# A change to a kernel

A Trainium2 kernel in raw Bass for eight cores. Each change is traced through the code before it is run; then its result is given, and at the end why.

## The reference

~~~python
import jax, jax.numpy as jnp
from jax import lax
import numpy as np
D_MODEL = 1024
BATCH = 8
SEQ = 2048
DEPTH = 4
DEC_BATCH = 128
DEC_SEQ = 4
PAST_LEN = 16384
PAGE_SIZE = 128
N_MIXERS = 2
N_CONV = (DEPTH + 1) // 2
N_POOL = DEPTH // 2
CONV_W = 3
POOL_WINDOWS = (2, 4, 8, 16)
N_POOL_GROUPS = len(POOL_WINDOWS)
POOL_GROUP = D_MODEL // N_POOL_GROUPS
POOL_HIST = max(POOL_WINDOWS) - 1
D_FF = 2816
N_NORMS = 6
EPS = 1e-6
kernel_name = "macaron_conv_pool_hybrid_step"
def rmsnorm(x, g):
    xf = x.astype(jnp.float32)
    y = xf * lax.rsqrt(jnp.mean(xf * xf, axis=-1, keepdims=True) + EPS)
    return (y * g.astype(jnp.float32)).astype(x.dtype)
def swiglu(h, w_gate, w_up, w_down):
    a = jnp.einsum('bsd,df->bsf', h, w_gate)
    b = jnp.einsum('bsd,df->bsf', h, w_up)
    return jnp.einsum('bsf,fd->bsd', jax.nn.silu(a) * b, w_down)
def conv_mixer(u, hist, w_in, kernel, w_out):
    s = u.shape[1]
    bcv = jnp.einsum('bsd,de->bse', u, w_in)
    gate_b, gate_c, v = jnp.split(bcv, 3, axis=-1)
    z = gate_c * v
    zf = jnp.concatenate([hist.astype(z.dtype), z], axis=1)
    conv = sum(kernel[k] * zf[:, k:k + s] for k in range(CONV_W))
    y = jnp.einsum('bsd,de->bse', gate_b * conv, w_out)
    return y, zf[:, -(CONV_W - 1):]
def pool_mixer(u, hist, start_pos, w_group, scale):
    s = u.shape[1]
    full = jnp.concatenate([hist.astype(u.dtype), u], axis=1)
    ff = full.astype(jnp.float32)
    cs = jnp.concatenate([jnp.zeros_like(ff[:, :1]), jnp.cumsum(ff, axis=1)], axis=1)
    pos = start_pos + jnp.arange(s)
    uf = u.astype(jnp.float32)
    outs = []
    for g, w in enumerate(POOL_WINDOWS):
        sl = slice(g * POOL_GROUP, (g + 1) * POOL_GROUP)
        lo = POOL_HIST + 1
        win_sum = cs[:, lo:lo + s, sl] - cs[:, lo - w:lo - w + s, sl]
        count = jnp.minimum(pos + 1, w).astype(jnp.float32)[None, :, None]
        diff = win_sum / count - uf[:, :, sl]
        outs.append(jnp.einsum('bsc,cd->bsd', diff.astype(u.dtype), w_group[g]))
    y = jnp.concatenate(outs, axis=-1) * scale
    return y, full[:, -POOL_HIST:]
def trunk(x, conv_hist, pool_hist, start_pos, norm_gains, ffn_w_gate, ffn_w_up, ffn_w_down,
          conv_w_in, conv_kernel, conv_w_out, pool_w_group, pool_scale):
    new_conv, new_pool = [], []
    for i in range(DEPTH):
        g = norm_gains[i]
        h = rmsnorm(x, g[0])
        x = x + 0.5 * rmsnorm(swiglu(h, ffn_w_gate[i, 0], ffn_w_up[i, 0], ffn_w_down[i, 0]), g[1])
        h = rmsnorm(x, g[2])
        j = i // N_MIXERS
        if i % N_MIXERS == 0:
            m, nh = conv_mixer(h, conv_hist[j], conv_w_in[j], conv_kernel[j], conv_w_out[j])
            new_conv.append(nh)
        else:
            m, nh = pool_mixer(h, pool_hist[j], start_pos, pool_w_group[j], pool_scale[j])
            new_pool.append(nh)
        x = x + rmsnorm(m, g[3])
        h = rmsnorm(x, g[4])
        x = x + 0.5 * rmsnorm(swiglu(h, ffn_w_gate[i, 1], ffn_w_up[i, 1], ffn_w_down[i, 1]), g[5])
    return x, jnp.stack(new_conv), jnp.stack(new_pool)
def setup_inputs(seed: int = 0) -> dict:
    key = jax.random.key(seed)
    ks = jax.random.split(key, 14)
    f32 = jnp.float32
    nrm = lambda k, shape, sc: jax.random.normal(k, shape, f32) * sc
    return {
        "x_prompt": nrm(ks[0], (BATCH, SEQ, D_MODEL), 1.0),
        "x_sample": nrm(ks[1], (DEC_BATCH, DEC_SEQ, D_MODEL), 1.0),
        "state_conv": nrm(ks[2], (N_CONV, DEC_BATCH, CONV_W - 1, D_MODEL), 1.0),
        "state_pool": nrm(ks[3], (N_POOL, DEC_BATCH, POOL_HIST, D_MODEL), 1.0),
        "norm_gains": 1.0 + nrm(ks[4], (DEPTH, N_NORMS, D_MODEL), 0.1),
        "ffn_w_gate": nrm(ks[5], (DEPTH, 2, D_MODEL, D_FF), D_MODEL ** -0.5),
        "ffn_w_up": nrm(ks[6], (DEPTH, 2, D_MODEL, D_FF), D_MODEL ** -0.5),
        "ffn_w_down": nrm(ks[7], (DEPTH, 2, D_FF, D_MODEL), D_FF ** -0.5),
        "conv_w_in": nrm(ks[8], (N_CONV, D_MODEL, 3 * D_MODEL), D_MODEL ** -0.5),
        "conv_kernel": nrm(ks[9], (N_CONV, CONV_W, D_MODEL), CONV_W ** -0.5),
        "conv_w_out": nrm(ks[10], (N_CONV, D_MODEL, D_MODEL), D_MODEL ** -0.5),
        "pool_w_group": nrm(ks[11], (N_POOL, N_POOL_GROUPS, POOL_GROUP, POOL_GROUP), POOL_GROUP ** -0.5),
        "pool_scale": 1.0 + nrm(ks[12], (N_POOL, D_MODEL), 0.1),
    }
def reference(x_prompt, x_sample, state_conv, state_pool, norm_gains, ffn_w_gate, ffn_w_up,
              ffn_w_down, conv_w_in, conv_kernel, conv_w_out, pool_w_group, pool_scale):
    conv_hist_p = jnp.zeros((N_CONV, x_prompt.shape[0], CONV_W - 1, D_MODEL), x_prompt.dtype)
    pool_hist_p = jnp.zeros((N_POOL, x_prompt.shape[0], POOL_HIST, D_MODEL), x_prompt.dtype)
    y_prompt, new_conv_prompt, new_pool_prompt = trunk(
        x_prompt, conv_hist_p, pool_hist_p, 0, norm_gains, ffn_w_gate, ffn_w_up, ffn_w_down,
        conv_w_in, conv_kernel, conv_w_out, pool_w_group, pool_scale)
    y_sample, new_conv_sample, new_pool_sample = trunk(
        x_sample, state_conv, state_pool, PAST_LEN, norm_gains, ffn_w_gate, ffn_w_up, ffn_w_down,
        conv_w_in, conv_kernel, conv_w_out, pool_w_group, pool_scale)
    return (y_prompt, y_sample, new_conv_prompt, new_conv_sample, new_pool_prompt, new_pool_sample)
~~~

## The kernel

This version passes the check below. Parts that the changes do not touch are left out, as marked.

~~~python
import collections
import numpy as np
import concourse.bass as bass
import concourse.mybir as mybir
from concourse.bass_utils import run_bass_kernel_spmd
F32 = mybir.dt.float32
BF16 = mybir.dt.bfloat16
AF = mybir.ActivationFunctionType
ALU = mybir.AluOpType
D = 1024
DFF = 2816
NCH = 8
NFC = 22
SEQ = 2048
NSQ = 16
NSM = NSQ * 4
NTOK = SEQ + NSM
TS = 424
NT = 5
LAST = NT - 1
NPL = SEQ - LAST * TS
HIST = 15
SW = NSQ * 19
RING = 8
SLOTW = 3072
NBIG = 7
NRS = 3
EPS = 1e-6
N_CORES = 8
N_LAYERS = 4
N_SLOTS = 4 * 44 + 2 * 11 + 2 * 1
TW = NCH * TS
TABLE_NS = 1283.0
LOAD_NS = 11000.0
def mm_ns(w):
    return 2.4 + w / 2.4
def dve_ns(n):
    return 160.0 + n / 0.96
def act_ns(n):
    return 172.0 + n / 1.2
def pool_ns(n):
    return 154.0 + 2.27 * n
class Prog:
    def __init__(self, nc):
        self.nc = nc
        self.eng = {}
        for name in ("pe", "act", "dve", "pool", "sp"):
            self.eng[name] = dict(sem=nc.alloc_semaphore("s_" + name), count=0, waited={}, ops=[])
        self.lastw = {}
        self.readers = {}
        self.dma_cnt = {}
        self.final_tokens = {}
        self.free = {n: 0.0 for n in self.eng}
        self.est_w = collections.defaultdict(float)
        self.est_r = collections.defaultdict(float)
        self.table = "silu"
    def dma_sem(self, name):
        s = self.nc.alloc_semaphore(name)
        self.dma_cnt[s.num] = 0
        return s
    def ready(self, reads, writes):
        t = 0.0
        for r in reads:
            t = max(t, self.est_w[r])
        for w in writes:
            t = max(t, self.est_w[w], self.est_r[w])
        return t
    def op(self, eng, fn, reads=(), writes=(), cost=500.0, dma_sem=None, final=False, table=None):
        e = self.eng[eng]
        deps = {}
        def add(tok):
            if tok is None:
                return
            k = tok[0].num
            if k not in deps or deps[k][1] < tok[1]:
                deps[k] = tok
        for r in reads:
            add(self.lastw.get(r))
        for w in writes:
            add(self.lastw.get(w))
            for tok in self.readers.get(w, {}).values():
                add(tok)
        waits = []
        for k, (sem, val) in deps.items():
            if eng == "pe" and sem is e["sem"]:
                continue
            if e["waited"].get(k, 0) >= val:
                continue
            e["waited"][k] = val
            waits.append((sem, val))
        if dma_sem is not None:
            self.dma_cnt[dma_sem.num] += 16
            tok = (dma_sem, self.dma_cnt[dma_sem.num])
            inc = (dma_sem, 16)
        else:
            e["count"] += 1
            tok = (e["sem"], e["count"])
            inc = (e["sem"], 1)
        e["ops"].append((waits, fn, inc))
        start = max(self.free[eng], self.ready(reads, writes))
        if table is not None and table != self.table:
            self.table = table
            start = max(self.free[eng] + TABLE_NS, start)
        if dma_sem is not None:
            self.free[eng] = start + 60.0
        else:
            self.free[eng] = start + cost
        end = start + cost + 60.0
        for r in reads:
            self.readers.setdefault(r, {})[tok[0].num] = tok
            self.est_r[r] = max(self.est_r[r], end)
        for w in writes:
            self.lastw[w] = tok
            self.readers[w] = {}
            self.est_w[w] = end
            self.est_r[w] = 0.0
        if final:
            self.final_tokens[tok[0].num] = tok
        return tok
    def emit(self):
# ... lines 121 to 123 left out
            def __init__(self, h):
                self._h = h
                self._pend = None
            def __getattr__(self, name):
                attr = getattr(self._h, name)
                if not callable(attr):
                    return attr
                def g(*a, **k):
                    ins = attr(*a, **k)
                    if self._pend is not None and hasattr(ins, "_wait_ge"):
                        s_, v_ = self._pend
                        self._pend = None
                        ins._wait_ge(s_, v_)
                    return ins
                return g
        def replay(name, h):
            px = FirstWait(h)
            for waits, fn, inc in self.eng[name]["ops"]:
                for s, v in waits[:-1]:
                    h.wait_ge(s, v)
                px._pend = waits[-1] if waits else None
                ins = fn(px)
                assert px._pend is None
                ins.then_inc(inc[0], inc[1])
        with nc.Block() as block:
            @block.tensor
            def _(h):
                replay("pe", h)
            @block.scalar
            def _(h):
                replay("act", h)
            @block.vector
            def _(h):
                replay("dve", h)
            @block.gpsimd
            def _(h):
                replay("pool", h)
            @block.sync
            def _(h):
                replay("sp", h)
                for s, v in finals:
                    h.wait_ge(s, v)
class Chain:
    def __init__(self):
        self.items = collections.deque()
    def op(self, eng, fn, reads=(), writes=(), **kw):
        self.items.append(("ops", [(eng, fn, list(reads), list(writes), kw)]))
    def group(self, ops):
        self.items.append(("ops", ops))
    def mark(self, m):
        self.items.append(("mark", m))
    def need(self, m):
        self.items.append(("need", m))
    def call(self, fn):
        self.items.append(("call", fn))
    def take(self, box):
        self.items.append(("take", box))
class Sched:
    SLACK = {"pe": 0.0, "act": 1200.0, "dve": 2200.0, "pool": 3000.0, "sp": 4000.0}
    AHEAD = {"pe": -300.0, "act": 300.0, "dve": 300.0, "pool": 600.0, "sp": 6000.0}
    def __init__(self, P):
        self.P = P
        self.chains = []
        self.done = set()
        self.floor = 0.0
        self.free_slots = None
    def now(self):
        return max(self.P.free["pe"], self.floor)
    def step(self, ch, forced):
        P = self.P
        kind, what = ch.items[0]
        if kind == "mark":
            self.done.add(what)
        elif kind == "need":
            if what not in self.done:
                return False
        elif kind == "call":
            what()
        else:
            if not forced:
                eng, fn, reads, writes, kw = what[0]
                now = self.now()
                if P.ready(reads, writes) > now + self.AHEAD[eng]:
                    return False
                if eng != "pe" and P.free[eng] > now + self.SLACK[eng]:
                    return False
            for eng, fn, reads, writes, kw in what:
                P.op(eng, fn, reads, writes, **kw)
        ch.items.popleft()
        return True
    def pump(self):
        for ch in self.chains:
            while ch.items and self.step(ch, False):
                pass
        self.chains = [c for c in self.chains if c.items]
    def force(self):
        for ch in self.chains:
            if not ch.items:
                continue
            kind, what = ch.items[0]
            if (kind == "need" and what not in self.done) or (kind == "take" and not self.free_slots):
                continue
            self.floor = max(self.floor, self.start_of(ch))
            assert self.step(ch, True)
            self.pump()
            return
        assert False, [c.items[0] for c in self.chains if c.items]
    def require(self, marker):
        self.pump()
        while marker not in self.done:
            self.force()
    def flush(self):
        self.pump()
        while self.chains:
            self.force()
def build_program():
    nc = bass.Bass("TRN2", target_bir_lowering=False)
    P = Prog(nc)
    S = Sched(P)
    x_in = nc.dram_tensor("x_in", [NT, 128, TW], F32, kind="ExternalInput").ap()
    sconv = nc.dram_tensor("sconv", [2, 128, NCH * NSQ * 2], F32, kind="ExternalInput").ap()
    spool = nc.dram_tensor("spool", [2, 128, NCH * SW], F32, kind="ExternalInput").ap()
    sold = nc.dram_tensor("sold", [2, NSQ, HIST, D], F32, kind="ExternalInput").ap()
    wstream = nc.dram_tensor("wstream", [N_SLOTS, 128, SLOTW], F32, kind="ExternalInput").ap()
    params_d = nc.dram_tensor("params", [128, 256], F32, kind="ExternalInput").ap()
    y_o = nc.dram_tensor("y_o", [NT, 128, TW], F32, kind="ExternalOutput").ap()
    cs_p = nc.dram_tensor("cs_p", [2, 128, NCH * 2], F32, kind="ExternalOutput").ap()
    cs_s = nc.dram_tensor("cs_s", [2, 128, NCH * NSQ * 2], F32, kind="ExternalOutput").ap()
    ps_p = nc.dram_tensor("ps_p", [2, 128, NCH * HIST], F32, kind="ExternalOutput").ap()
    ps_n = nc.dram_tensor("ps_n", [2, 128, NCH * NSM], F32, kind="ExternalOutput").ap()
    ps_old = nc.dram_tensor("ps_old", [2, NSQ, HIST - 4, D], F32, kind="ExternalOutput").ap()
    xd = nc.dram_tensor("xd", [NT, 128, TW], F32, kind="Internal").ap()
    hT = nc.alloc_sbuf_tensor("hT", [128, NT, NCH, TS], BF16)
    acc = nc.alloc_sbuf_tensor("acc", [128, NBIG, TW], F32)
    accb = acc.bitcast(BF16).reshape([128, NBIG, 2, NCH, TS])
    acc4 = acc.reshape([128, NBIG, NCH, TS])
    ring = nc.alloc_sbuf_tensor("ring", [128, RING, SLOTW], BF16)
    gt = nc.alloc_sbuf_tensor("gt", [128, 2, 4, TS], BF16)
    sa = nc.alloc_sbuf_tensor("sa", [128, 2, TS], F32)
    rs = nc.alloc_sbuf_tensor("rs", [128, NRS, TS], F32)
    params = nc.alloc_sbuf_tensor("params_sb", [128, 256], F32)
    ones_bf = nc.alloc_sbuf_tensor("ones_bf", [128, 128], BF16)
    epst = nc.alloc_sbuf_tensor("epst", [128, 2], F32)
    ZW = 2 + NPL + NSQ * 6
    zfw = nc.alloc_sbuf_tensor("zf", [128, 2 * ZW], F32)
    zf = [zfw[:, i * ZW:(i + 1) * ZW] for i in range(2)]
    tb = nc.alloc_sbuf_tensor("tb", [128, 2, TS], F32)
    zc = nc.alloc_sbuf_tensor("zc", [128, NCH, 2], F32)
    chist = nc.alloc_sbuf_tensor("chist", [128, NCH, NSQ * 2], F32)
    poolh = nc.alloc_sbuf_tensor("poolh", [128, NCH, HIST], F32)
    pw = nc.alloc_sbuf_tensor("pw", [128, 2048], BF16)
    samp = nc.alloc_sbuf_tensor("samp", [128, NCH * NSM], F32)
    psamp = samp[:, :].rearrange("p (c k) -> p c k", c=NCH)
    csamp = samp[:, 0:NCH * NSQ * 2].rearrange("p (c k) -> p c k", c=NCH)
    invc = nc.alloc_sbuf_tensor("invc", [128, 4, 16], F32)
    tmpf = nc.alloc_sbuf_tensor("tmpf", [128, 2, 16], F32)
    psa = [nc.alloc_psum_tensor(f"psa{i}", [128, 512], F32) for i in range(4)]
    pso = [nc.alloc_psum_tensor(f"pso{i}", [128, 512], F32) for i in range(3)]
    pss = nc.alloc_psum_tensor("pss", [128, 512], F32)
    ring_sem = [P.dma_sem(f"ring{i}") for i in range(RING)]
    xl_sem = [P.dma_sem(f"xl{i}") for i in range(NBIG)]
    xst_sem = [P.dma_sem(f"xst{i}") for i in range(NBIG)]
    us_sem = [P.dma_sem(f"us{i}") for i in range(2)]
    misc_sem = P.dma_sem("misc")
    chist_sem = P.dma_sem("chist")
    csp_sem = P.dma_sem("csp")
    css_sem = P.dma_sem("css")
    psp_sem = P.dma_sem("psp")
    psn_sem = P.dma_sem("psn")
    h2h_sem = P.dma_sem("h2h")
    pw_sem = P.dma_sem("pw")
    cnt = {"psa": 0, "pso": 0, "q": 0, "chain": 0}
    def next_psa():
        i = cnt["psa"] % 4
        cnt["psa"] += 1
        return i
    def next_pso():
        i = cnt["pso"] % 3
        cnt["pso"] += 1
        return i
    SUBS = []
    for l in range(N_LAYERS):
        SUBS.append(("ffn", l, 0))
        SUBS.append(("conv" if l % 2 == 0 else "pool", l, 0))
        SUBS.append(("ffn", l, 1))
    HALVES = [tuple(range((NT + 1) // 2)), tuple(range((NT + 1) // 2, NT))]
    LATE = [tuple(range(NT // 2)), tuple(range(NT // 2, NT))]
# ... lines 311 to 314 left out
    b_ = 0
    for si, (kind, l, s_) in enumerate(SUBS):
        wbase.append(b_)
        base.append(len(order))
        n = {"ffn": NFC, "conv": 11, "pool": 1}[kind]
        if kind != "pool":
            for _ in HALVES:
                order += range(b_, b_ + n)
# ... lines 323 to 325 left out
    def issue_slots(upto):
        while ws["issued"] < min(upto, len(order)):
            i = ws["issued"]
            s = i % RING
            P.op("pool", lambda g, s=s, i=i: g.dma_start(out=ring[:, s, :], in_=wstream[order[i]]),
                 writes=[("slot", s)], dma_sem=ring_sem[s], cost=9000.0)
            ws["issued"] += 1
    def release(idxs):
        ws["rel"].update(idxs)
        while ws["ptr"] in ws["rel"]:
            ws["rel"].discard(ws["ptr"])
            ws["ptr"] += 1
        issue_slots(ws["ptr"] + RING)
# ... lines 339 to 341 left out
    def acc_take():
        if not acc_free:
            S.require(("accfree", acc_n["freed"]))
        return acc_free.popleft()
    def acc_give(a):
        acc_free.append(a)
        S.done.add(("accfree", acc_n["freed"]))
        acc_n["freed"] += 1
    def akeys(a, lo=0, hi=TW):
        return [("acc", a, c) for c in range(lo // TS, (hi - 1) // TS + 1)]
    def hkeys(t, cs=range(NCH)):
        return [("h", c, t) for c in cs]
    def okeys(box, cs=range(NCH)):
        return [("of", box, c) for c in cs]
    def gcol(l, n, c):
        return (l * 6 + n) * 8 + c
    def v4(ap):
        return ap.rearrange("p (s k) -> p s k", k=4)
    def npr_of(t):
        return TS if t < LAST else NPL
    def wid(t):
        return TS if t < LAST else NPL + NSM
    P.op("sp", lambda h: h.dma_start(out=params[:], in_=params_d), writes=[("params",)], dma_sem=misc_sem, cost=3000.0)
    P.op("dve", lambda v: v.memset(ones_bf[:], 1.0), writes=[("ones",)], cost=100.0)
    P.op("dve", lambda v: v.memset(epst[:, 0:1], EPS), writes=[("eps",)], cost=100.0)
    P.op("dve", lambda v: v.memset(epst[:, 1:2], 4.0 * EPS), writes=[("eps",)], cost=100.0)
    for g in range(4):
        w = 2 << g
        P.op("dve", lambda v, g=g, w=w: v.memset(invc[:, g, :], 1.0 / w), writes=[("invc", g)], cost=100.0)
        for i in range(min(w - 1, HIST)):
            P.op("dve", lambda v, g=g, i=i: v.memset(invc[:, g, i:i + 1], 1.0 / (i + 1)), writes=[("invc", g)], cost=100.0)
    issue_slots(1)
    amap = {}
    def ch_square(ch, src_fn, skeys_fn, t):
        w = wid(t)
        for half in range(2):
            cs = range(half * 4, half * 4 + 4)
            ch.op("act", lambda a, half=half: a.activation(out=hT[:, t, half * 4:half * 4 + 4, 0:w], in_=src_fn(half), func=AF.Square),
                  reads=skeys_fn(cs), writes=hkeys(t, cs), cost=act_ns(4 * w))
    def ch_stats(ch, t, s, half):
        w = wid(t)
        def f(pe):
            for c in range(NCH):
                mm = pe.matmul(pss[:, 0:w], lhsT=ones_bf[:], rhs=hT[:, t, c, 0:w], start=(c == 0), stop=(c == NCH - 1))
            return mm
        sc = (4.0 if half else 1.0) / D
        ei = 1 if half else 0
        ch.group([
            ("pe", f, hkeys(t) + [("ones",)], [("pss",)], dict(cost=8 * mm_ns(w))),
            ("act", lambda a: a.activation(out=pss[:, 0:w], in_=pss[:, 0:w], func=AF.Ln, scale=sc, bias=epst[:, ei:ei + 1]),
             [("pss",), ("eps",)], [("pss",)], dict(cost=act_ns(w) + 65.0, table="lnexp")),
            ("act", lambda a: a.activation(out=rs[:, s, 0:w], in_=pss[:, 0:w], func=AF.Exp, scale=-0.5),
             [("pss",)], [("rs", s)], dict(cost=act_ns(w), table="lnexp")),
        ])
    def ch_post(ch, l, n, t, s, A, X, half, keep=False):
        w = wid(t)
        ch_square(ch, lambda hf: acc4[:, A["a"], hf * 4:hf * 4 + 4, 0:w], lambda cs: okeys(A, cs), t)
        ch_stats(ch, t, s, half)
        for hf in range(2):
            for c in range(hf * 4, hf * 4 + 4):
                gc_ = gcol(l, n, c)
                ch.op("dve", lambda v, c=c, gc_=gc_: v.scalar_tensor_tensor(
                    out=acc4[:, A["a"], c, 0:w], in0=acc4[:, A["a"], c, 0:w], scalar=params[:, gc_:gc_ + 1], in1=rs[:, s, 0:w],
                    op0=ALU.mult, op1=ALU.mult),
                    reads=[("of", A, c), ("rs", s), ("params",)], writes=[("of", A, c)], cost=dve_ns(w) + 40.0)
            cs = range(hf * 4, hf * 4 + 4)
            eng = "dve" if hf == 1 else "pool"
            ch.op(eng, lambda g_, hf=hf: g_.tensor_tensor(
                out=acc4[:, X["a"], hf * 4:hf * 4 + 4, 0:w], in0=acc4[:, X["a"], hf * 4:hf * 4 + 4, 0:w],
                in1=acc4[:, A["a"], hf * 4:hf * 4 + 4, 0:w], op=ALU.add),
                reads=okeys(X, cs) + okeys(A, cs), writes=okeys(X, cs), cost=dve_ns(4 * w) if eng == "dve" else pool_ns(4 * w))
        if not keep:
            ch.call(lambda: acc_give(A["a"]))
    def ch_load(ch, t, src):
        X = {}
        ch.take(X)
        ch.op("sp", lambda h: h.dma_start(out=acc4[:, X["a"], :, :], in_=src[t].rearrange("p (c k) -> p c k", c=NCH)),
              reads=[("xd", t)] if src is xd else [], writes=okeys(X), dma_sem=lambda: xl_sem[X["a"]], cost=LOAD_NS)
        return X
    def ch_store(ch, t, X, dst):
        ch.op("sp", lambda h: h.dma_start(out=dst[t].rearrange("p (c k) -> p c k", c=NCH), in_=acc4[:, X["a"], :, :]),
              reads=okeys(X), writes=[("xd", t)], dma_sem=lambda: xst_sem[X["a"]], final=dst is y_o, cost=10000.0)
    def ch_pre(ch, l, n, t, s, X):
        w = wid(t)
        ch_square(ch, lambda hf: acc4[:, X["a"], hf * 4:hf * 4 + 4, 0:w], lambda cs: okeys(X, cs), t)
        ch_stats(ch, t, s, False)
        for c in range(NCH):
            gc_ = gcol(l, n, c)
            ch.op("dve", lambda v, c=c, gc_=gc_: v.scalar_tensor_tensor(
                out=hT[:, t, c, 0:w], in0=acc4[:, X["a"], c, 0:w], scalar=params[:, gc_:gc_ + 1], in1=rs[:, s, 0:w],
                op0=ALU.mult, op1=ALU.mult),
                reads=[("of", X, c), ("rs", s), ("params",)], writes=[("h", c, t)], cost=dve_ns(w) + 40.0)
        ch.call(lambda: acc_give(X["a"]))
    def ch_pool(ch, l, si, t, s, A, X):
        j = l // 2
        npr = npr_of(t)
        W = HIST + npr
        UW = 2 * W
        smp = t == LAST
        U = [0, UW] if not smp else [0, 0]
        a_of = lambda: A["a"]
        A0 = 2 * UW if not smp else UW
        AW = 2 * max(W, SW)
        H = [A0 + AW, A0 + AW + 2 * SW]
        acf = lambda lo, n: acc[:, a_of(), lo:lo + n]
        pair = lambda lo, w_: acf(lo, 2 * w_).rearrange("p (i k) -> p i k", k=w_)
        zfl = lambda n, w_: zfw[:, 0:n].rearrange("p (i k) -> p i k", k=w_)
        aw = lambda lo, hi: [("of", A, c) for c in range(lo // TS, (hi - 1) // TS + 1)]
        uk = lambda i: ("pu", t, i)
        ak = ("pa", t)
# ... lines 452 to 455 left out
        else:
            ch.op("dve", lambda v: v.memset(poolh[:], 0.0), writes=[("poolh", g) for g in range(4)], cost=130.0)
        if smp:
            for g in range(2):
                ch.op("sp", lambda h, g=g: h.dma_start(out=acf(H[g], 2 * SW), in_=spool[j, :, g * 2 * SW:(g + 1) * 2 * SW]),
                      writes=[hk(g)] + aw(H[g], H[g] + 2 * SW), dma_sem=us_sem[g], cost=3000.0)
        def windows(src, srck, dst2, tot, w, wn):
            sh = 1
            i = 0
            while sh < w:
                dst, dk = dst2[i % 2]
                lo = 2 * sh - 1
                ch.op("pool", lambda g_, dst=dst, src=src, lo=lo, sh=sh, tot=tot: g_.tensor_tensor(
                    out=dst()[:, :, lo:tot], in0=src()[:, :, lo:tot], in1=src()[:, :, lo - sh:tot - sh], op=ALU.add),
                    reads=srck, writes=dk, cost=pool_ns(2 * tot))
                src, srck = dst, dk
                sh *= 2
                i += 1
            return src, srck
        for g in range(4):
# ... lines 476 to 479 left out
            uks = [uk(ui if not smp else 0)]
            ch.op("pool", lambda g_, u=u, g=g: g_.tensor_copy(out=u()[:, :, 0:HIST], in_=poolh[:, 2 * g:2 * g + 2, :]),
                  reads=[("poolh", g)], writes=uks + first, cost=260.0)
            for i in range(2):
                c = 2 * g + i
                gc_ = gcol(l, 2, c)
                ch.op("dve", lambda v, u=u, i=i, c=c, gc_=gc_, npr=npr: v.scalar_tensor_tensor(
                    out=u()[:, i, HIST:HIST + npr], in0=acc4[:, X["a"], c, 0:npr], scalar=params[:, gc_:gc_ + 1], in1=rs[:, s, 0:npr],
                    op0=ALU.mult, op1=ALU.mult),
                    reads=[("of", X, c), ("rs", s), ("params",)], writes=uks, cost=dve_ns(npr) + 40.0)
            ch.op("pool", lambda g_, u=u, g=g, npr=npr: g_.tensor_copy(out=poolh[:, 2 * g:2 * g + 2, :], in_=u()[:, :, npr:npr + HIST]),
                  reads=uks, writes=[("poolh", g)], cost=260.0)
            firsta = aw(A0, A0 + AW) if g == 0 else []
            WA = lambda: pair(A0, W)
            WB = lambda: zfl(UW, W)
            if g == 0:
                ch.op("pool", lambda g_, WA=WA, u=u, W=W: g_.tensor_tensor(out=WA()[:, :, 1:W], in0=u()[:, :, 1:W], in1=u()[:, :, 0:W - 1], op=ALU.add),
                      reads=uks, writes=[ak] + firsta, cost=pool_ns(2 * W))
                win, wk = WA, [ak]
            else:
                win, wk = windows(u, uks, [(WA, [ak]), (WB, zk)], W, w, 2)
            ch.op("dve", lambda v, win=win, u=u, g=g, w=w, npr=npr: v.scalar_tensor_tensor(
                out=hT[:, t, 2 * g:2 * g + 2, 0:npr], in0=win()[:, :, HIST:HIST + npr], scalar=1.0 / w, in1=u()[:, :, HIST:HIST + npr],
                op0=ALU.mult, op1=ALU.subtract),
                reads=wk + uks, writes=hkeys(t, (2 * g, 2 * g + 1)), cost=dve_ns(2 * npr))
            if t == 0:
                for i in range(2):
                    ch.op("dve", lambda v, win=win, g=g, i=i: v.tensor_tensor(out=tmpf[:, i, 0:HIST], in0=win()[:, i, HIST:2 * HIST], in1=invc[:, g, 0:HIST], op=ALU.mult),
                          reads=wk + [("invc", g)], writes=[("tmpf", i)], cost=120.0)
                    ch.op("dve", lambda v, u=u, g=g, i=i: v.tensor_tensor(out=hT[:, t, 2 * g + i, 0:HIST], in0=tmpf[:, i, 0:HIST], in1=u()[:, i, HIST:2 * HIST], op=ALU.subtract),
                          reads=[("tmpf", i)] + uks, writes=[("h", 2 * g + i, t)], cost=120.0)
            if smp:
                hb = g % 2
                us = lambda hb=hb: pair(H[hb], SW)
                usk = [hk(hb)]
                us4 = lambda hb=hb, i=0: acf(H[hb] + i * SW, SW).rearrange("p (s k) -> p s k", k=19)
                for i in range(2):
                    c = 2 * g + i
                    gc_ = gcol(l, 2, c)
                    ch.op("dve", lambda v, us4=us4, i=i, c=c, gc_=gc_: v.scalar_tensor_tensor(
                        out=us4(i=i)[:, :, HIST:19], in0=v4(acc4[:, X["a"], c, NPL:NPL + NSM]), scalar=params[:, gc_:gc_ + 1], in1=v4(rs[:, s, NPL:NPL + NSM]),
                        op0=ALU.mult, op1=ALU.mult),
                        reads=[("of", X, c), ("rs", s), ("params",)] + usk, writes=usk, cost=250.0)
                    ch.op("act", lambda a, us4=us4, i=i, c=c: a.activation(out=v4(psamp[:, c, :]), in_=us4(i=i)[:, :, HIST:19], func=AF.Copy),
                          reads=usk, writes=[("samp",)], cost=260.0)
                As = lambda: pair(A0, SW)
                Bs = lambda: zfl(2 * SW, SW)
                wins, wsk = windows(us, usk, [(As, [ak]), (Bs, zk)], SW, w, 2)
                for i in range(2):
                    c = 2 * g + i
                    ch.op("dve", lambda v, wins=wins, us4=us4, i=i, c=c, w=w: v.scalar_tensor_tensor(
                        out=v4(hT[:, t, c, NPL:NPL + NSM]), in0=wins()[:, i, :].rearrange("p (s k) -> p s k", k=19)[:, :, HIST:19], scalar=1.0 / w,
                        in1=us4(i=i)[:, :, HIST:19], op0=ALU.mult, op1=ALU.subtract),
                        reads=wsk + usk, writes=[("h", c, t)], cost=250.0)
                if g + 2 < 4:
                    g2 = g + 2
                    ch.op("sp", lambda h, g2=g2, hb=hb: h.dma_start(out=acf(H[hb], 2 * SW), in_=spool[j, :, g2 * 2 * SW:(g2 + 1) * 2 * SW]),
                          writes=usk, dma_sem=us_sem[hb], cost=3000.0)
            if g == 3:
                ch.call(lambda: acc_give(X["a"]))
        ch.mark(("winend", si, t))
        wsk_all = [uk(0), uk(1), ak, hk(0), hk(1)]
        for dc in range(NCH):
            g, dsub = dc // 2, dc % 2
            box = {}
            def fp(pe, g=g, dsub=dsub, box=box):
                for cc in range(2):
                    o_ = (g * 2 + cc) * 256 + dsub * 128
                    mm = pe.matmul(pso[box["io"]][:, 0:wid(t)], lhsT=pw[:, o_:o_ + 128], rhs=hT[:, t, 2 * g + cc, 0:wid(t)],
                                   start=(cc == 0), stop=(cc == 1))
                return mm
            sc = 240 + j * 8 + dc
            ch.items.append(("pool_out", (box, fp, g, dc, sc, t, a_of, wsk_all)))
        if smp:
            ch.op("sp", lambda h: h.dma_start(out=ps_n[j], in_=samp[:, :]),
                  reads=[("samp",)], dma_sem=psn_sem, final=True, cost=3000.0)
            ch.op("sp", lambda h: h.dma_start(out=ps_p[j], in_=poolh[:].rearrange("p c k -> p (c k)")),
                  reads=[("poolh", g) for g in range(4)], dma_sem=psp_sem, final=True, cost=3000.0)
    def resolve(keys):
        out = []
        for k in keys:
            out.append(("acc", k[1]["a"], k[2]) if k[0] == "of" else k)
        return out
    def lazy(kw):
        d = kw.get("dma_sem")
        return dict(kw, dma_sem=d()) if callable(d) else kw
    def start_of(ch):
        kind, what = ch.items[0]
        if kind != "ops":
            return 0.0
        eng, fn, reads, writes, kw = what[0]
        return max(P.ready(resolve(reads), resolve(writes)), P.free[eng]) - S.AHEAD[eng]
    S.start_of = start_of
    step0 = S.step
    def step(ch, forced):
        kind, what = ch.items[0]
        if kind == "take":
# ... lines 577 to 579 left out
            ch.items.popleft()
            return True
        if kind == "pool_out":
            box, fp, g, dc, sc, t, a_of, wsk_all = what
            io = cnt["pso"] % 3
            reads = hkeys(t, (2 * g, 2 * g + 1)) + [("pw",)]
            if not forced:
                if P.ready(reads, [("pso", io)]) > S.now() - 300.0 or P.free["act"] > S.now() + 900.0:
                    return False
            box["io"] = next_pso()
            P.op("pe", fp, reads=reads, writes=[("pso", io)], cost=2 * mm_ns(wid(t)))
            a = a_of()
            P.op("act", lambda e, io=io, dc=dc, sc=sc, a=a: e.activation(out=acc4[:, a, dc, 0:wid(t)], in_=pso[io][:, 0:wid(t)], func=AF.Copy, scale=params[:, sc:sc + 1]),
                 reads=[("pso", io), ("params",)], writes=[("acc", a, dc)] + wsk_all, cost=act_ns(wid(t)) + 30.0)
            ch.items.popleft()
            return True
        if kind == "ops":
            ch.items[0] = ("ops", [(e_, f_, resolve(r_), resolve(w_), lazy(k_)) for e_, f_, r_, w_, k_ in what])
# ... lines 598 to 603 left out
    def make_chain(si, t):
        kind, l, s_ = SUBS[si] if si >= 0 else (None, 0, 0)
        ch = Chain()
        k = cnt["chain"]
        cnt["chain"] += 1
        s = k % NRS
        if k >= NRS:
            ch.need(("chain", k - NRS))
        if si < 0:
            X = ch_load(ch, t, x_in)
            nxt = SUBS[0]
        else:
            A = {}
            ch.need(("fin", si, t))
            ch.call(lambda: A.update(a=amap.pop(t)))
            if k >= 2:
                ch.need(("x", k - 2))
            X = ch_load(ch, t, xd if si else x_in)
            nxt = SUBS[si + 1] if si + 1 < len(SUBS) else None
            n = 3 if kind == "conv" else (1 if s_ == 0 else 5)
            if nxt is not None and nxt[0] == "pool":
                ch_post(ch, l, n, t, s, A, X, True, keep=True)
                ch_store(ch, t, X, xd)
                ch_square(ch, lambda hf, X=X: acc4[:, X["a"], hf * 4:hf * 4 + 4, 0:wid(t)], lambda cs, X=X: okeys(X, cs), t)
                ch_stats(ch, t, s, False)
                ch_pool(ch, l, si + 1, t, s, A, X)
                ch.mark(("x", k))
                X = ch_load(ch, t, xd)
                ch_post(ch, l, 3, t, s, A, X, False)
                si += 1
                nxt = SUBS[si + 1]
            else:
                ch_post(ch, l, n, t, s, A, X, kind == "ffn")
            ch_store(ch, t, X, xd if nxt is not None else y_o)
        if nxt is not None:
            nk, nl, ns = nxt
            ch_pre(ch, nl, 2 if nk == "conv" else (0 if ns == 0 else 4), t, s, X)
            ch.mark(("h", si + 1, t))
        ch.mark(("x", k))
        ch.mark(("chain", k))
        S.chains.append(ch)
    outs = collections.deque()
    def run_outs(n):
        for _ in range(min(n, len(outs))):
            outs.popleft()()
            S.pump()
    def slot_ready(idx):
        while ws["issued"] <= idx:
            assert outs, ("slot not loaded", idx, ws)
            run_outs(1)
    def ffn(si, groups):
# ... lines 655 to 660 left out
        units = []
        for k, ts in enumerate(sets_of[si]):
            units += [(base[si] + k * NFC, gi, t, t == ts[-1]) for gi in range(ng) for t in ts]
        if si + 1 < len(SUBS) and SUBS[si + 1][0] == "pool":
            P.op("pool", lambda g: g.dma_start(out=pw[:], in_=wstream[wbase[si + 1], :, 0:2048]), writes=[("pw",)], dma_sem=pw_sem, cost=8000.0)
        for t in range(NT):
            make_chain(si, t)
        for ui, (b0, gi, t, closes) in enumerate(units):
            u = ui % 2
            G = groups[gi]
# ... lines 671 to 673 left out
            for jj in range(G):
# ... lines 675 to 679 left out
                ia, ib = next_psa(), next_psa()
                def fa(pe, s, i, off, t=t, w=w):
                    for k in range(NCH):
                        mm = pe.matmul(psa[i][:, 0:w], lhsT=ring[:, s, off + k * 128:off + (k + 1) * 128],
                                       rhs=hT[:, t, k, 0:w], start=(k == 0), stop=(k == NCH - 1))
                    return mm
                P.op("pe", lambda pe, fa=fa, s=s, ia=ia: fa(pe, s, ia, 0), reads=hkeys(t) + [("slot", s)], writes=[("psa", ia)], cost=8 * mm_ns(w))
                P.op("pe", lambda pe, fa=fa, s=s, ib=ib: fa(pe, s, ib, 1024), reads=hkeys(t) + [("slot", s)], writes=[("psa", ib)], cost=8 * mm_ns(w))
                P.op("act", lambda a, ia=ia, q=q, w=w: a.activation(out=sa[:, q, 0:w], in_=psa[ia][:, 0:w], func=AF.Silu),
                     reads=[("psa", ia)], writes=[("sa", q)], cost=act_ns(w), table="silu")
                P.op("dve", lambda v, ib=ib, q=q, u=u, jj=jj, w=w: v.tensor_tensor(
                    out=gt[:, u, jj, 0:w], in0=psa[ib][:, 0:w], in1=sa[:, q, 0:w], op=ALU.mult),
                    reads=[("psa", ib), ("sa", q)], writes=[("g", u, jj)], cost=dve_ns(w))
                S.pump()
                run_outs(-(-len(outs) // (G - jj)))
            slots = [(b0 + gs[gi] + jj) % RING for jj in range(G)]
            for c in range(NCH):
                def out(c=c, gi=gi, t=t, u=u, G=G, slots=slots, b0=b0, closes=closes, w=w):
# ... lines 698 to 700 left out
                    io = next_pso()
                    def fo(pe):
                        for jj in range(G):
                            mm = pe.matmul(pso[io][:, 0:w], lhsT=ring[:, slots[jj], 2048 + c * 128:2048 + (c + 1) * 128],
                                           rhs=gt[:, u, jj, 0:w], start=(jj == 0), stop=(jj == G - 1))
                        return mm
                    P.op("pe", fo, reads=[("g", u, jj) for jj in range(G)] + [("slot", s) for s in slots], writes=[("pso", io)], cost=G * mm_ns(w))
                    if gi == 0:
                        P.op("act", lambda e: e.activation(out=acc4[:, a, c, 0:w], in_=pso[io][:, 0:w], func=AF.Copy),
                             reads=[("pso", io)], writes=[("acc", a, c)], cost=act_ns(w))
                    else:
                        P.op("dve", lambda v: v.tensor_tensor(out=acc4[:, a, c, 0:w], in0=pso[io][:, 0:w], in1=acc4[:, a, c, 0:w], op=ALU.add),
                             reads=[("pso", io), ("acc", a, c)], writes=[("acc", a, c)], cost=dve_ns(w))
                    if c == NCH - 1:
                        if closes:
                            release(range(b0 + gs[gi], b0 + gs[gi + 1]))
                        if gi == ng - 1:
                            S.done.add(("fin", si, t))
                outs.append(out)
    def conv(si):
        kind, l, s_ = SUBS[si]
        j = l // 2
        for t in range(NT):
            make_chain(si, t)
        kcol = lambda k, c: 192 + (j * 3 + k) * 8 + c
        P.op("sp", lambda h: h.dma_start(out=chist[:].rearrange("p c k -> p (c k)"), in_=sconv[j]), writes=[("chist",)], dma_sem=chist_sem, cost=3000.0)
        P.op("dve", lambda v: v.memset(zc[:], 0.0), writes=[("zc", c) for c in range(NCH)], cost=100.0)
        zn = 0
        for hi, ts in enumerate(HALVES):
            b0 = base[si] + hi * 11
            bslot = {}
            def b2(c, t):
                return accb[:, bslot[t], (t - ts[0]) % 2, c, 0:wid(t)]
            def b2key(c, t):
                return ("acc", bslot[t], ((t - ts[0]) % 2) * 4 + c // 2)
            for c in range(NCH):
                for t in ts:
                    if c == 0:
                        S.require(("h", si, t))
                        bslot[t] = bslot[t - 1] if (t - ts[0]) % 2 else acc_take()
                    slot_ready(b0 + c)
                    conv_step(j, c, t, (b0 + c) % RING, zn % 2, b2(c, t), b2key(c, t), kcol)
                    zn += 1
                    if t == ts[-1]:
                        release([b0 + c])
                    S.pump()
                    run_outs(2)
            if hi == 1:
                P.op("sp", lambda h: h.dma_start(out=cs_s[j], in_=samp[:, 0:NCH * NSQ * 2]), reads=[("samp",)], dma_sem=css_sem, final=True, cost=3000.0)
                P.op("sp", lambda h: h.dma_start(out=cs_p[j], in_=zc[:].rearrange("p c k -> p (c k)")), reads=[("zc", c) for c in range(NCH)], dma_sem=csp_sem, final=True, cost=3000.0)
            slot_ready(b0 + 10)
            wslots = [(b0 + 8 + i) % RING for i in range(3)]
            for t in ts:
# ... lines 754 to 756 left out
                for dc in range(NCH):
                    io = next_pso()
                    def fw(pe, dc=dc, io=io, w=w, bs=[b2(cc, t) for cc in range(NCH)], wslots=wslots):
                        for cc in range(NCH):
                            mm = pe.matmul(pso[io][:, 0:w], lhsT=ring[:, wslots[cc // 3], (cc % 3) * 1024 + dc * 128:(cc % 3) * 1024 + (dc + 1) * 128],
                                           rhs=bs[cc], start=(cc == 0), stop=(cc == NCH - 1))
                        return mm
                    P.op("pe", fw, reads=[b2key(cc, t) for cc in range(NCH)] + [("slot", s_) for s_ in wslots], writes=[("pso", io)], cost=8 * mm_ns(w))
                    P.op("act", lambda e, dc=dc, io=io, a=a, w=w: e.activation(out=acc4[:, a, dc, 0:w], in_=pso[io][:, 0:w], func=AF.Copy),
                         reads=[("pso", io)], writes=[("acc", a, dc)], cost=act_ns(w))
                    S.pump()
                S.done.add(("fin", si, t))
                if t == ts[-1] or (t - ts[0]) % 2:
                    acc_give(bslot[t])
# ... lines 771 to 773 left out
    def conv_step(j, c, t, s, zi, bb, bk, kcol):
# ... lines 775 to 779 left out
        if not smp:
            z = zfw[:, zi * ZW:zi * ZW + 2 + TS]
        zk = ("zf", zi)
        tk = ("tb", zi)
        P.op("pool", lambda g_: g_.tensor_copy(out=z[:, 0:2], in_=zc[:, c, :]), reads=[("zc", c)], writes=[zk], cost=240.0)
        if smp:
            P.op("pool", lambda g_: g_.tensor_copy(out=zs[:, :, 0:2], in_=chist[:, c, :].rearrange("p (s k) -> p s k", k=2)),
                 reads=[("chist",)], writes=[zk], cost=240.0)
        io = next_pso()
        ic, iv = next_psa(), next_psa()
        for bank, bkey, off in ((psa[ic], ("psa", ic), 1024), (psa[iv], ("psa", iv), 2048), (pso[io], ("pso", io), 0)):
            def fm(pe, bank=bank, off=off):
                for k in range(NCH):
                    mm = pe.matmul(bank[:, 0:w], lhsT=ring[:, s, off + k * 128:off + (k + 1) * 128], rhs=hT[:, t, k, 0:w],
                                   start=(k == 0), stop=(k == NCH - 1))
                return mm
            P.op("pe", fm, reads=hkeys(t) + [("slot", s)], writes=[bkey], cost=8 * mm_ns(w))
        q = cnt["q"] % 2
        cnt["q"] += 1
        P.op("act", lambda a: a.activation(out=sa[:, q, 0:w], in_=psa[ic][:, 0:w], func=AF.Copy),
             reads=[("psa", ic)], writes=[("sa", q)], cost=act_ns(w))
        P.op("dve", lambda v: v.tensor_tensor(out=z[:, 2:2 + npr], in0=psa[iv][:, 0:npr], in1=sa[:, q, 0:npr], op=ALU.mult),
             reads=[("psa", iv), ("sa", q)], writes=[zk], cost=dve_ns(npr))
        if smp:
            P.op("dve", lambda v: v.tensor_tensor(
                out=zs[:, :, 2:6], in0=v4(psa[iv][:, NPL:w]), in1=v4(sa[:, q, NPL:w]), op=ALU.mult),
                reads=[("psa", iv), ("sa", q)], writes=[zk], cost=200.0)
        k0, k1, k2 = kcol(0, c), kcol(1, c), kcol(2, c)
        P.op("act", lambda a: a.activation(out=tb[:, zi, 0:npr], in_=z[:, 0:npr], func=AF.Copy, scale=params[:, k0:k0 + 1]),
             reads=[zk, ("params",)], writes=[tk], cost=act_ns(npr) + 60.0)
        if smp:
# ... lines 811 to 833 left out
        P.op("sp", lambda h, j=j: h.dma_start(out=ps_old[j], in_=sold[j, :, 4:HIST, :]), dma_sem=h2h_sem, final=True, cost=3000.0)
# ... lines 835 to 843 left out
def _kblock(w):
    return w.reshape(8, 128, w.shape[1]).transpose(1, 0, 2).reshape(128, 8 * w.shape[1])
# ... lines 846 to 872 left out
def build_params(norm_gains, conv_kernel, pool_scale):
    pr = np.zeros((128, 256), np.float32)
    pr[:, 0:192] = norm_gains.reshape(24, 8, 128).transpose(2, 0, 1).reshape(128, 192)
    pr[:, 192:240] = conv_kernel.reshape(6, 8, 128).transpose(2, 0, 1).reshape(128, 48)
    pr[:, 240:256] = pool_scale.reshape(2, 8, 128).transpose(2, 0, 1).reshape(128, 16)
    return pr
_NC_CACHE = {}
def kernel(x_prompt, x_sample, state_conv, state_pool, norm_gains, ffn_w_gate, ffn_w_up, ffn_w_down,
# ... lines 881 to 893 left out
        sp = np.zeros((2, 128, NCH, NSQ, 19), np.float32)
# ... lines 895 to 902 left out
    R = res.results
# ... lines 904 to 922 left out
~~~

## The check

Each version is built for the chip and then run in the instruction-level simulator with its race detector on. The run must end, and the outputs must be finite and agree with the reference within bounds. A version can fail by a data race, a semaphore race, a deadlock, NaN or inf, wrong values, a read of memory that it has not written, or a refusal by the build. The simulator fills memory that was never written with NaN and refuses most reads of bytes that still belong to an earlier tile.

## Change 1, to the kernel above

~~~diff
--- before.py
+++ after.py
@@ -179,8 +179,8 @@
     def take(self, box):
         self.items.append(("take", box))
 class Sched:
-    SLACK = {"pe": 0.0, "act": 1200.0, "dve": 2200.0, "pool": 3000.0, "sp": 4000.0}
-    AHEAD = {"pe": -300.0, "act": 300.0, "dve": 300.0, "pool": 600.0, "sp": 6000.0}
+    SLACK = {"pe": 0.0, "act": 1200.0, "dve": 3000.0, "pool": 3000.0, "sp": 4000.0}
+    AHEAD = {"pe": -300.0, "act": 1000.0, "dve": 1000.0, "pool": 1000.0, "sp": 6000.0}
     def __init__(self, P):
         self.P = P
         self.chains = []
@@ -261,6 +261,7 @@
     gt = nc.alloc_sbuf_tensor("gt", [128, 2, 4, TS], BF16)
     sa = nc.alloc_sbuf_tensor("sa", [128, 2, TS], F32)
     rs = nc.alloc_sbuf_tensor("rs", [128, NRS, TS], F32)
+    ssum = nc.alloc_sbuf_tensor("ssum", [128, 2, TS], F32)
     params = nc.alloc_sbuf_tensor("params_sb", [128, 256], F32)
     ones_bf = nc.alloc_sbuf_tensor("ones_bf", [128, 128], BF16)
     epst = nc.alloc_sbuf_tensor("epst", [128, 2], F32)
@@ -269,12 +270,12 @@
     zf = [zfw[:, i * ZW:(i + 1) * ZW] for i in range(2)]
     tb = nc.alloc_sbuf_tensor("tb", [128, 2, TS], F32)
     zc = nc.alloc_sbuf_tensor("zc", [128, NCH, 2], F32)
-    chist = nc.alloc_sbuf_tensor("chist", [128, NCH, NSQ * 2], F32)
     poolh = nc.alloc_sbuf_tensor("poolh", [128, NCH, HIST], F32)
     pw = nc.alloc_sbuf_tensor("pw", [128, 2048], BF16)
     samp = nc.alloc_sbuf_tensor("samp", [128, NCH * NSM], F32)
     psamp = samp[:, :].rearrange("p (c k) -> p c k", c=NCH)
     csamp = samp[:, 0:NCH * NSQ * 2].rearrange("p (c k) -> p c k", c=NCH)
+    chist = samp[:, NCH * NSQ * 2:2 * NCH * NSQ * 2].rearrange("p (c k) -> p c k", c=NCH)
     invc = nc.alloc_sbuf_tensor("invc", [128, 4, 16], F32)
     tmpf = nc.alloc_sbuf_tensor("tmpf", [128, 2, 16], F32)
     psa = [nc.alloc_psum_tensor(f"psa{i}", [128, 512], F32) for i in range(4)]
@@ -380,14 +381,19 @@
                   reads=skeys_fn(cs), writes=hkeys(t, cs), cost=act_ns(4 * w))
     def ch_stats(ch, t, s, half):
         w = wid(t)
+        for i, (o, a, b, rd, wr) in enumerate((
+                (ssum[:, :, 0:w], hT[:, t, 0:2, 0:w], hT[:, t, 2:4, 0:w], hkeys(t, range(4)), [("ssum",)]),
+                (ssum[:, :, 0:w], ssum[:, :, 0:w], hT[:, t, 4:6, 0:w], [("ssum",)] + hkeys(t, (4, 5)), [("ssum",)]),
+                (hT[:, t, 0:2, 0:w], ssum[:, :, 0:w], hT[:, t, 6:8, 0:w], [("ssum",)] + hkeys(t, (6, 7)), hkeys(t, (0, 1))))):
+            ch.op("dve", lambda v, o=o, a=a, b=b: v.tensor_tensor(out=o, in0=a, in1=b, op=ALU.add), reads=rd, writes=wr, cost=dve_ns(2 * w))
         def f(pe):
-            for c in range(NCH):
-                mm = pe.matmul(pss[:, 0:w], lhsT=ones_bf[:], rhs=hT[:, t, c, 0:w], start=(c == 0), stop=(c == NCH - 1))
+            for c in range(2):
+                mm = pe.matmul(pss[:, 0:w], lhsT=ones_bf[:], rhs=hT[:, t, c, 0:w], start=(c == 0), stop=(c == 1))
             return mm
         sc = (4.0 if half else 1.0) / D
         ei = 1 if half else 0
         ch.group([
-            ("pe", f, hkeys(t) + [("ones",)], [("pss",)], dict(cost=8 * mm_ns(w))),
+            ("pe", f, hkeys(t, (0, 1)) + [("ones",)], [("pss",)], dict(cost=2 * mm_ns(w))),
             ("act", lambda a: a.activation(out=pss[:, 0:w], in_=pss[:, 0:w], func=AF.Ln, scale=sc, bias=epst[:, ei:ei + 1]),
              [("pss",), ("eps",)], [("pss",)], dict(cost=act_ns(w) + 65.0, table="lnexp")),
             ("act", lambda a: a.activation(out=rs[:, s, 0:w], in_=pss[:, 0:w], func=AF.Exp, scale=-0.5),
@@ -521,7 +527,7 @@
                         op0=ALU.mult, op1=ALU.mult),
                         reads=[("of", X, c), ("rs", s), ("params",)] + usk, writes=usk, cost=250.0)
                     ch.op("act", lambda a, us4=us4, i=i, c=c: a.activation(out=v4(psamp[:, c, :]), in_=us4(i=i)[:, :, HIST:19], func=AF.Copy),
-                          reads=usk, writes=[("samp",)], cost=260.0)
+                          reads=usk, writes=[("samp",), ("chist",)], cost=260.0)
                 As = lambda: pair(A0, SW)
                 Bs = lambda: zfl(2 * SW, SW)
                 wins, wsk = windows(us, usk, [(As, [ak]), (Bs, zk)], SW, w, 2)
@@ -552,7 +558,7 @@
             ch.items.append(("pool_out", (box, fp, g, dc, sc, t, a_of, wsk_all)))
         if smp:
             ch.op("sp", lambda h: h.dma_start(out=ps_n[j], in_=samp[:, :]),
-                  reads=[("samp",)], dma_sem=psn_sem, final=True, cost=3000.0)
+                  reads=[("samp",), ("chist",)], dma_sem=psn_sem, final=True, cost=3000.0)
             ch.op("sp", lambda h: h.dma_start(out=ps_p[j], in_=poolh[:].rearrange("p c k -> p (c k)")),
                   reads=[("poolh", g) for g in range(4)], dma_sem=psp_sem, final=True, cost=3000.0)
     def resolve(keys):
@@ -723,7 +729,7 @@
         for t in range(NT):
             make_chain(si, t)
         kcol = lambda k, c: 192 + (j * 3 + k) * 8 + c
-        P.op("sp", lambda h: h.dma_start(out=chist[:].rearrange("p c k -> p (c k)"), in_=sconv[j]), writes=[("chist",)], dma_sem=chist_sem, cost=3000.0)
+        P.op("sp", lambda h: h.dma_start(out=samp[:, NCH * NSQ * 2:2 * NCH * NSQ * 2], in_=sconv[j]), writes=[("chist",)], dma_sem=chist_sem, cost=3000.0)
         P.op("dve", lambda v: v.memset(zc[:], 0.0), writes=[("zc", c) for c in range(NCH)], cost=100.0)
         zn = 0
         for hi, ts in enumerate(HALVES):
~~~

### Trace

1. The diff in order.
- `SLACK` and `AHEAD`: dve slack 2200 to 3000; act, dve and pool ahead to 1000. Emission order only.
- `ssum`: new SBUF tensor [128, 2, 424] F32, one copy.
- `chist`: becomes a view of `samp` columns 256..511.
- `ch_stats`: three DVE adds fold eight chunks of squares into `hT` chunks 0 and 1 through `ssum`; the matmul takes two chunks into `pss`.
- `psamp` writer and `ps_n` DMA gain the key `("chist",)`.
- The `sconv` load targets `samp[:, 256:512]`.

2. Space, in bytes per partition. hT 33920, acc 94976, ring 49152, gt 6784, sa 3392, rs 5088, ssum 3392, params 1024, ones 256, epst 8, zf 2*450*4 = 3600, tb 3392, zc 64, poolh 480, pw 4096, samp 2048, invc 256, tmpf 128. The total is 212056. The Trainium skill's SBUF page gives about 208 KiB usable. It fits by about 800; rounding epst and zf to 32 adds 40. The old `chist` (1024) could not have stayed as well.

3. Does the `chist` view lose data? `samp` has 8*64 = 512 columns; `csamp` is 0..255 and `chist` 256..511, so they are disjoint. `psamp` covers both and writes `[("samp",), ("chist",)]`, thus waiting for the pool-engine copies that read `("chist",)` and for the `cs_s` DMA. `ps_n` reads both keys, so the layer-2 `sconv` load (writer of `("chist",)`) waits on `psn_sem`. The layer-1 `ps_n` op precedes the mark `("h", si + 1, t)` in its chain, and the following ffn needs that tile before it can produce conv's input, so it is emitted before the layer-2 load. The load is [128, 256] on both sides. This hunk holds.

4. Are the new adds legal? Both inputs are SBUF on partitions 0..127, shape [128, 2, w], so start quadrants agree. bf16 and F32 inputs are converted to the engine's internal fp32. `o`, `a`, `b` are bound as defaults. The last add writes `hT` chunks 0,1 with in0 from `ssum` and in1 chunks 6,7: no overlap. The sum (0+2+4+6, 1+3+5+7) is complete, with one bf16 rounding at the end, which the matmul averages over 256 values. The pe op reads `hkeys(t, (0, 1))`, both written by that add; later writes to chunks 2..7 follow the DVE reads through the reader table. Numerically sound within one chain.

5. `ssum` is one buffer under one key for all chains, and each add is its own `ch.op`, whereas the `pss` sequence sits in one `ch.group`. Can another chain's first add land between this chain's first and second? Up to three chains live: `ch.need(("chain", k - NRS))`, with `need(("x", k - 2))` before a load, so k and k+1 do run together. `step` may return False after any single add, and `pump` then moves to the next chain.

6. First trips: the input chains. One add costs 160 + 848/0.96 = 1043, so its result is due at start + 1103. In `pump`, chain 0 at its second add and chain 1 at its first both face the same `est_w[("ssum",)]`. Chain 0 is earlier in the list and is asked first. Example: with now = 26395, the ffn's DVE multiply frees DVE at 27057; chain 1's first add runs 27057 to 28160. Its second add needs 28160 <= 27395, which is false, so it stops. Chain 2's first add writes `ssum` and is refused by the same number. At now = 29261 chain 1 is asked first and goes on. The order among pre-only chains survives.

7. That example also shows the hold time. In an ffn each pump follows two 8-matmul ops, about 2870 ns, and the DVE multiply starts about 60 after `now`. Each add therefore ends beyond now + 1000, and typically one add is emitted per pump. `ssum` stays live across three pumps, from the first add to the third.

8. Middle trips: chains with `si >= 0`. Such a chain calls `ch_stats` twice: in `ch_post`, and again in `ch_pre` (or the second `ch_square`/`ch_stats` before `ch_pool`). Tiles finish in sequence, about four pumps (11 us) apart for a four-slot group. From post statistics to pre statistics a chain spends eight DVE multiplies of about 642, adds of about 1900 and 4000, and two squares of 1585, roughly 20 us with waiting. So chain k reaches its second statistics while chain k+1 is in its first.

9. Now the list order works the other way. Suppose k+1 emits its first add in pump p, while k waits for its squares. In pump p+1 `now` is about 2900 later, `ssum`'s estimate is past, k's squares are due, and `for ch in self.chains` asks k first. Chain k emits `ssum = h0:2 + h2:4` of its own tile. k+1's second add then adds its chunks 4,5 to k's partial sum, and k's second add reads a buffer with the other tile's contribution. Nothing in `Chain` marks a need around the adds.

10. Does the dependency table catch it? `op` orders k's write after k+1's earlier accesses, and k+1's read after k's write. Every access is ordered by a semaphore, so there is no race and no stall; the table sees a legal later write. All values are sums of squares, positive and finite, so Ln and Exp give finite `rs`.

11. Size of the error. The replaced part is half or more of a token's sum of squares, taken from another tile and another quantity (ffn output against residual x), and the other chain's sum can gain extra terms. The norm's scale for every token of that tile moves by tens of percent and passes into the residual.

12. Is it met? There are 12 sublayers of five tiles, with most neighbouring tiles overlapping, against a window of two pumps each time. Missing every one is improbable. The raised `AHEAD` of 1000 still lies below 1103, so it does not make the three adds go out together when DVE is busy. Parts of `step` and `ffn` are left out; the shown `step` handles "ops" items singly.

13. Weighing: space, aliasing and operand rules close. The remaining fault is `ssum` shared by interleaved chains, dependent on estimated times but with many openings, and silent. The forecast is finite wrong values.

Verdict before the run: it gives wrong values (chance of passing: 14 in 100).

### Result

The version gave wrong values.

~~~text
output 0 (8, 2048, 1024): relative error 2.061e-01 (under 2e-2 is asked for); farthest at (5, 1890, 358): 5.622621059417725 for -0.320547878742218
output 1 (128, 4, 1024): relative error 3.818e-01 (under 2e-2 is asked for); farthest at (27, 3, 9): -1.9994415044784546 for 3.537492036819458
output 2 (2, 8, 2, 1024): relative error 3.908e-01 (under 2e-2 is asked for); farthest at (1, 3, 0, 136): -7.162562847137451 for -3.291862964630127
output 3 (2, 128, 2, 1024): relative error 3.848e-01 (under 2e-2 is asked for); farthest at (1, 57, 1, 954): -6.769207954406738 for -2.5134851932525635
output 4 (2, 8, 15, 1024): relative error 3.624e-01 (under 2e-2 is asked for); farthest at (1, 4, 2, 756): -0.18765798211097717 for 1.8523569107055664
output 5 (2, 128, 15, 1024): relative error 1.741e-01 (under 2e-2 is asked for); farthest at (1, 102, 14, 991): -0.6629131436347961 for 1.6005611419677734
~~~

## Trying a fix

Step 9 found it: `ssum` has one copy and each add is a separate `ch.op`, so overlapping chains mix tiles. Finite relative errors from 1.741e-01 (output 5) to 3.908e-01 (output 2) fit steps 10 and 11. One `ch.group` must hold the adds; a second 3392-byte copy exceeds the roughly 800 left.

~~~diff
--- before.py
+++ after.py
@@ -382,9 +382,11 @@
     def ch_stats(ch, t, s, half):
         w = wid(t)
-        for i, (o, a, b, rd, wr) in enumerate((
+        adds = []
+        for o, a, b, rd, wr in (
                 (ssum[:, :, 0:w], hT[:, t, 0:2, 0:w], hT[:, t, 2:4, 0:w], hkeys(t, range(4)), [("ssum",)]),
                 (ssum[:, :, 0:w], ssum[:, :, 0:w], hT[:, t, 4:6, 0:w], [("ssum",)] + hkeys(t, (4, 5)), [("ssum",)]),
-                (hT[:, t, 0:2, 0:w], ssum[:, :, 0:w], hT[:, t, 6:8, 0:w], [("ssum",)] + hkeys(t, (6, 7)), hkeys(t, (0, 1))))):
-            ch.op("dve", lambda v, o=o, a=a, b=b: v.tensor_tensor(out=o, in0=a, in1=b, op=ALU.add), reads=rd, writes=wr, cost=dve_ns(2 * w))
+                (hT[:, t, 0:2, 0:w], ssum[:, :, 0:w], hT[:, t, 6:8, 0:w], [("ssum",)] + hkeys(t, (6, 7)), hkeys(t, (0, 1)))):
+            adds.append(("dve", lambda v, o=o, a=a, b=b: v.tensor_tensor(out=o, in0=a, in1=b, op=ALU.add), rd, wr, dict(cost=dve_ns(2 * w))))
+        ch.group(adds)
         def f(pe):
             for c in range(2):
~~~

`step` emits every member of a group before another chain is asked, so `ssum` is dead again after the third add, whatever the estimates. The folded sums pass on in `hT` chunks of the chain's own tile, and `pss` keeps its group. Space is unchanged. The remaining risk is a second fault behind the moved `chist` or the shifted emission order, for instance scratch guarded only by left-out lines of `ch_pool`; the printed keys give no sign of one. Chance of passing: 88 in 100.

The patched version passed the check.

The run confirms that grouping the three adds was enough for the simulated check; the patched version was not run on a chip. It cures the fault and keeps every hunk of the change. It gives up emitting other chains' items between the adds, and separate readiness tests for the second and third. "One `ch.group` must hold the adds" is too strong: marks that keep other chains out would also do. No other printed place needs mending.

## Why change 1 failed

The rule comes from the code: a key in `op` orders accesses in the order in which they are emitted, and it does not keep another chain from being emitted in between; one indivisible item, such as a `ch.group`, or a `need` on a mark, does. Before the change the norm statistics kept no partial sum in SBUF. Their partial sum lived in `pss`, inside one matmul op of the group that also held its readers.

A chip would be harmed too: the wrong order is in the emitted instruction stream itself, and its semaphores enforce it.

The trace in hindsight. The forecast was right. Steps 5 and 9 decided it.

Step 7 is false in "each pump follows two 8-matmul ops": `run_outs` also calls `S.pump()` after every output op, so pumps come closer together while outputs are queued. The same omission is in step 8's "about four pumps (11 us) apart", which leaves out the output matmuls, and in step 9's "about 2900 later". Step 8's "calls `ch_stats` twice" is also not general: a chain that leads into a pool sublayer calls it four times, and a chain of the last sublayer once. Step 9 does not show that k+1's second add comes next after k's first: `pump` asks k first again, so if k's second and third adds are ready they go out before it. Then k's sum is clean and only k+1's sum is wrong; k's sum is spoiled only where k has to wait between its adds while k+1 may go on. None of this changes the cause.

Steps 6 to 8 and 12 rest on estimated times, with parts of `step` and `ffn` left out; step 12's "improbable" was a guess that the result supports. The patched version differs from the failing one only in the grouping, so its pass shows that the interleaving did occur. It also leaves the `chist` alias and the bf16 partial sums without a failure in simulation, though no run tested either alone.

To carry over. When a scheduler interleaves chains item by item, check that any new scratch buffer shared by chains is written and last read inside one indivisible item, or that a `need` on a mark keeps the other chains off it until its last read; dependency keys order the accesses but do not keep another chain out between them.
